# RMS normalisation of rows with gain, followed by a matrix product

A Trainium2 kernel in Tile, and a series of changes to it. Each change is traced through the code, then its result is given.

The kernel treats `x` as 128 tiles of 128 rows: SP loads stretches of tiles into two `xt` buffers, ACT squares them into `ssq`, and ACT's square root and DVE's reciprocal give `rstd`. POOL casts tiles to bf16; PE transposes pairs of bf16 as fp32 words into the two one-bank `tp` buffers, DVE copies them into `xT`, and some tiles are turned by DVE `move` blocks into `xTq` instead. PE multiplies by the gamma-scaled bf16 weights into three two-bank accumulators `ops`, ACT (even tiles) and DVE (odd tiles) scale the sums into three `ot` buffers, and SP stores them. All operations are first listed with the named cells that they read and write; `Order.emit` then issues them inside one critical section, deriving every semaphore wait from those cells and from what each engine already knows. Each transfer has its own semaphore there, and SP finally waits for the stores that nothing else awaited.

## The reference

~~~python
import numpy as np
def setup_inputs():
    batch, seq, dim, out_dim = 16, 1024, 512, 768
    return {
        "x": np.random.randn(batch, seq, dim).astype(np.float32),
        "gamma": np.ones(dim, dtype=np.float32),
        "weight": np.random.randn(dim, out_dim).astype(np.float32) * 0.1,
        "eps": np.float32(1e-5),
    }
def reference(x: np.ndarray, gamma: np.ndarray, weight: np.ndarray,
              eps: float) -> np.ndarray:
    rms = np.sqrt(np.mean(x ** 2, axis=-1, keepdims=True) + eps)
    x_norm = x / rms * gamma
    return np.matmul(x_norm, weight).astype(np.float32)
import numpy as _np_drawn
_drawn = setup_inputs
def setup_inputs():
    _np_drawn.random.seed(186132697)
    return _drawn()
~~~

## The kernel

This version passes the check below.

~~~python
from contextlib import ExitStack
import concourse.bass as bass
import concourse.tile as tile
from concourse import bass_utils, mybir
from concourse._compat import with_exitstack
from concourse import _compat as _cc
_cc.warn_once_per_call_stack = lambda *a, **k: None
if hasattr(_cc, "log"):
    _cc.log.warn_once_per_call_stack = lambda *a, **k: None
F32 = mybir.dt.float32
BF16 = mybir.dt.bfloat16
AF = mybir.ActivationFunctionType
P = 128
WIDE = 512
class Order:
    def __init__(self, tc):
        self.tc, self.ops = tc, []
    def add(self, proc, engine, issue, reads=(), writes=()):
        self.ops.append((proc, engine, issue, list(reads), list(writes)))
    def transfer(self, engine, issue, reads=(), writes=()):
        self.add(None, engine, issue, reads, writes)
    def emit(self):
        nc = self.tc.nc
        streams = {id(e): n for n, e in enumerate((nc.tensor, nc.vector, nc.scalar, nc.gpsimd, nc.sync))}
        writer, readers = {}, {}
        known = [dict() for _ in streams]
        clocks, needs, place = [], [], []
        count = [0] * len(streams)
        for n, (proc, engine, _, reads, writes) in enumerate(self.ops):
            at = streams[id(engine)]
            if proc is None:
                me, turn = ("transfer", n), 1
            else:
                count[at] += 1
                me, turn = at, count[at]
            written = {writer[cell] for cell in reads + writes if cell in writer}
            read = {d for cell in writes for d in readers.get(cell, ())}
            need = []
            for d in sorted(written | read, reverse=True):
                who, when = place[d]
                if who == me and (engine is nc.tensor or d not in written):
                    continue
                if known[at].get(who, 0) < when:
                    need.append(d)
                    for k, v in clocks[d].items():
                        known[at][k] = max(known[at].get(k, 0), v)
            clock = dict(known[at])
            clock[me] = turn
            place.append((me, turn))
            clocks.append(clock)
            needs.append(need)
            for cell in reads:
                readers.setdefault(cell, []).append(n)
            for cell in writes:
                writer[cell], readers[cell] = n, []
        awaited = {d for need in needs for d in need}
        last = [n for n, (me, _) in enumerate(place) if not isinstance(me, int) and n not in awaited]
        sems, marks, done = {}, {}, {}
        for n in sorted(awaited | set(last)):
            me = place[n][0]
            if me not in sems:
                sems[me] = self.tc.alloc_semaphore(f"done{len(sems)}")
            done[me] = done.get(me, 0) + (1 if isinstance(me, int) else 16)
            marks[n] = (sems[me], done[me])
        for n, (proc, engine, issue, _, _) in enumerate(self.ops):
            for d in needs[n]:
                engine.wait_ge(*marks[d])
            ins = issue()
            if n in marks:
                ins.then_inc(marks[n][0], 1 if isinstance(place[n][0], int) else 16)
        for n in last:
            nc.sync.wait_ge(*marks[n])
@with_exitstack
def kernel_body(
    ctx: ExitStack,
    tc: tile.TileContext,
    x: bass.AP,
    gamma: bass.AP,
    weight: bass.AP,
    eps: float,
    out: bass.AP,
):
    nc = tc.nc
    PE, DVE, ACT, POOL, SP = nc.tensor, nc.vector, nc.scalar, nc.gpsimd, nc.sync
    order = Order(tc)
    def run(engine, issue, reads=(), writes=()):
        order.add(1, engine, issue, reads, writes)
    x = x.flatten_outer_dims()
    out = out.flatten_outer_dims()
    N, D = x.shape
    _, O = out.shape
    K = D // P
    NT = N // P
    NP = NT // 2
    XG, OG = 16, 8
    AHEAD = 20
    def stretches(group, parts):
        first, size, i = {}, {}, 0
        for g in range(NT // group):
            for n in parts.get(g, [group]):
                for t in range(i, i + n):
                    first[t], size[t] = i, n
                i += n
        return first, size
    last = NT // OG - 1
    x_first, x_size = stretches(XG, {0: [2, 2, 4, 8], **{g: [8, 8] for g in (1, 2, 5, 6, 7)}})
    o_first, o_size = stretches(OG, {0: [2, 2, 4], 1: [4, 4], last: [4, 4]})
    def rows(ap, i, n):
        base, t = (x_first[i], x_size[i]) if i < XG else (i - i % XG, XG)
        return ap[base * P:(base + t) * P, :].rearrange("(p t) d -> p t d", t=t)[:, i - base:i - base + n, :]
    def sb(name, shape, dtype):
        return nc.alloc_sbuf_tensor(name, shape, dtype).ap()
    g_row = sb("g_row", [2, P, 2], F32)
    w_f32 = sb("w_f", [P, K, O], F32)
    w_bf = sb("w_bf", [P, K, O], BF16)
    warm = sb("warm", [P, WIDE], BF16)
    eps_sb = sb("eps_sb", [P, 1], F32)
    ident_f = sb("ident_f", [P, P], F32)
    g_sb = sb("g_sb", [P, 2, 2], F32)
    xt = [sb(f"xt{n}", [P, XG, D], F32) for n in range(2)]
    xb = [sb(f"xb{n}", [P, 8, D], BF16) for n in range(2)]
    jk = [sb(f"jk{n}", [P, D], BF16) for n in range(2)]
    xT = [sb(f"xT{n}", [P, 2, 2, P, 2], BF16) for n in range(4)]
    xq = [sb(f"xq{n}", [P, 4, D], BF16) for n in range(2)]
    xTq = [sb(f"xTq{n}", [P, 4, 2, P, 2], BF16) for n in range(2)]
    ot = [sb(f"ot{n}", [P, OG, O], F32) for n in range(3)]
    ssq = sb("ssq", [P, NT], F32)
    rms = sb("rms", [P, NT], F32)
    rstd = sb("rstd", [P, NT], F32)
    psum = nc.alloc_psum_tensor("ps", [P, 8 * WIDE], F32).ap()
    ops = [psum[:, 2 * WIDE * n:2 * WIDE * (n + 1)] for n in range(3)]
    tp = [psum[:, WIDE * n:WIDE * (n + 1)].rearrange("p (t h m) -> p t h m", t=2, h=2) for n in (6, 7)]
    def cells(name, slot, i, n=1):
        return [(name, slot, t) for t in range(i, i + n)]
    def x_of(i, n=1):
        return xt[i // XG % 2][:, i % XG:i % XG + n, :], cells("x", i // XG % 2, i % XG, n)
    def load(i):
        dst, to = x_of(i, x_size[i])
        order.transfer(SP, lambda: SP.dma_start(out=dst, in_=rows(x, i, x_size[i])), writes=to)
    starts = [i for i in range(NT) if x_first[i] == i]
    def load_until(i):
        while starts and starts[0] < i:
            load(starts.pop(0))
    def cast(i, n=1):
        src, of = x_of(i, n)
        s = i // 8 % 2
        run(POOL, lambda: POOL.tensor_copy(out=xb[s][:, i % 8:i % 8 + n, :], in_=src), of, cells("xb", s, i % 8, n))
    squares = [0]
    def square(i):
        src, of = x_of(i)
        j = squares[0] % 2
        squares[0] += 1
        run(ACT, lambda: ACT.activation(out=jk[j], in_=src[:, 0, :], func=AF.Square, accum_out=ssq[:, i:i + 1]),
            of, [("jk", j), ("ssq", i)])
    def root(i, n):
        s = slice(i, i + n)
        run(ACT, lambda: ACT.activation(out=rms[:, s], in_=ssq[:, s], func=AF.Sqrt, scale=1.0 / D, bias=eps_sb),
            [("ssq", t) for t in range(i, i + n)] + ["eps"], [("rms", i)])
        run(DVE, lambda: DVE.reciprocal(out=rstd[:, s], in_=rms[:, s]), [("rms", i)],
            [("rstd", t) for t in range(i, i + n)])
    def norms(i, n):
        for t in range(n):
            square(i + t)
        root(i, n)
    NORM_GROUPS = [(5, 2), (7, 4)] + [(f, 4) for f in range(11, NP - 5, 4)] + [(NP - 5, 5)]
    norm_end = {f + s - 1: (2 * f, 2 * s) for f, s in NORM_GROUPS}
    norm_turns = {3: [5], 4: [6], 5: [7, 8], 6: [9, 10], **{j: [j + 4] for j in range(7, NP - 6)}, NP - 6: [NP - 2, NP - 1]}
    def norms_of_group(j):
        square(2 * j)
        square(2 * j + 1)
        if j in norm_end:
            root(*norm_end[j])
    def transpose_word(j, t, h):
        s = j // 4 % 2
        words = xb[s].rearrange("p a d -> p (a d)").bitcast(F32)
        lo = (j % 4 * 2 + t) * (D // 2) + h * P
        run(PE, lambda: PE.transpose(out=tp[j % 2][:, t, h, :], in_=words[:, lo:lo + P], identity=ident_f),
            cells("xb", s, j % 4 * 2 + t) + ["ident"], [("tp", j % 2)])
    xT_of = {}
    def evac(j, t=0, n=2):
        src = tp[j % 2].rearrange("p t h m -> p t (h m)").bitcast(BF16)
        dst = xT[j % 4].rearrange("p t h m c -> p t (h m c)")
        run(DVE, lambda: DVE.tensor_copy(out=dst[:, t:t + n, :], in_=src[:, t:t + n, :]),
            [("tp", j % 2)], cells("xT", j % 4, t, n))
        for a in range(t, t + n):
            xT_of[2 * j + a] = (xT[j % 4][:, a], ("xT", j % 4, a))
    def transpose_tile(i):
        for h in range(2):
            transpose_word(i // 2, i % 2, h)
        evac(i // 2, i % 2, 1)
    B = 32
    quad_moves = []
    def quad_of(j):
        return j // 2 if (2 * j) % XG >= XG - 4 and 2 * j >= XG else None
    def cast_quad(q):
        src, of = x_of(4 * q, 4)
        s = 4 * q // XG % 2
        run(POOL, lambda: POOL.tensor_copy(out=xq[s], in_=src), of, [("xq", s)])
        for t in range(4):
            xT_of[4 * q + t] = (xTq[s][:, t], ("xTq", s))
        words = xq[s].rearrange("p t d -> p (t d)").bitcast(F32).rearrange("p (a w) -> p a w", w=P)
        turned = xTq[s].rearrange("p t h m c -> p (t h m c)").bitcast(F32).rearrange("p (a m) -> p a m", m=P)
        for tokens in range(0, P, B):
            for features in range(0, P, B):
                quad_moves.append((turned[features:features + B, :, tokens:tokens + B],
                                   words[tokens:tokens + B, :, features:features + B], s))
    def move(dst, src, s):
        run(DVE, lambda: DVE.transpose(out=dst, in_=src), [("xq", s)], [("xTq", s)])
    def move_quad(n):
        for _ in range(min(n, len(quad_moves))):
            move(*quad_moves.pop(0))
    def scale(engine, dst, src, r, reads, writes):
        if engine is ACT:
            run(ACT, lambda: ACT.mul(out=dst, in_=src, mul=r), reads, writes)
        else:
            run(DVE, lambda: DVE.tensor_single_scalar(out=dst, in_=src, scalar=r, op=mybir.AluOpType.mult), reads, writes)
    turns = iter(range(NT + 1))
    def accumulator():
        return next(turns) % 3
    def store(i):
        first, n = o_first[i], o_size[i]
        s = first // OG % 3
        if i == first + n - 1:
            src = ot[s][:, first % OG:first % OG + n, :]
            order.transfer(SP, lambda: SP.dma_start(out=rows(out, first, n), in_=src), reads=cells("ot", s, first % OG, n))
    def hold(lhsT, cell):
        run(PE, lambda: PE.ldweights(lhsT), [cell])
    def product(dst, lhsT, rhs, start, stop, reads, writes):
        run(PE, lambda: PE.add_instruction(mybir.InstMatmult(
            name=nc.get_next_instruction_name(), engine=mybir.EngineType.PE,
            ins=[PE.lower_ap(rhs), PE.lower_ap(lhsT)], outs=[PE.lower_ap(dst)],
            start_tensor_calc=start, stop_tensor_calc=stop, tile_size=(P, P), tile_position=(0, 0), ldweights=False)),
            reads, writes)
    def matmuls(i, a, ks, feed=None):
        block, cell = xT_of[i]
        for k in ks:
            lhsT = block[:, k // 2, :, k % 2]
            hold(lhsT, cell)
            for half, lo, hi in ((0, 0, WIDE), (1, WIDE, O)):
                product(ops[a][:, lo:hi], lhsT, w_bf[:, k, lo:hi], k == 0, k == K - 1,
                        [cell, ("w", k, half)], [("ops", a, half)])
            if feed:
                feed()
    def finish_tile(i, a, engine):
        s = i // OG % 3
        scale(engine, ot[s][:, i % OG, :], ops[a][:, :O], rstd[:, i:i + 1],
              [("ops", a, 0), ("ops", a, 1), ("rstd", i)], [("ot", s, i % OG)])
        store(i)
    def feeder(pairs, gaps, alone=False):
        queue = [(j, t, h) for j in pairs for t in range(2) for h in range(2)]
        calls = iter(gaps)
        def feed():
            for _ in range(next(calls)):
                j, t, h = queue.pop(0)
                transpose_word(j, t, h)
                if alone and h == 1:
                    evac(j, t, 1)
                elif (t, h) == (1, 1):
                    evac(j)
        return feed
    order.transfer(ACT, lambda: ACT.dma_start(out=g_row, in_=gamma.rearrange("(h w c) -> h w c", w=P, c=2)), writes=["g_row"])
    run(ACT, lambda: ACT.preload_act_table(AF.Sqrt))
    wv = weight.rearrange("(h w c) o -> w h (c o)", w=P, c=2)
    def load_weights(h):
        order.transfer(SP, lambda: SP.dma_start(out=w_f32[:, 2 * h:2 * h + 2, :].rearrange("p c o -> p (c o)"), in_=wv[:, h, :]),
                       writes=[("w_f", 2 * h), ("w_f", 2 * h + 1)])
    load_until(2)
    load_weights(0)
    load_weights(1)
    load_until(2 * XG)
    run(DVE, lambda: DVE.memset(warm, 0.0), [], ["warm"])
    run(DVE, lambda: DVE.memset(eps_sb, float(eps)), [], ["eps"])
    run(POOL, lambda: POOL.memset(ident_f, 0.0), [], ["ident"])
    run(POOL, lambda: POOL.affine_select(out=ident_f, in_=ident_f, compare_op=mybir.AluOpType.not_equal, fill=1.0, base=0,
                                         pattern=[[-1, P]], channel_multiplier=1), ["ident"], ["ident"])
    spare = accumulator()
    def warm_up(n):
        hold(warm[:, :P], "warm")
        for _ in range(n):
            product(ops[spare][:, :WIDE], warm[:, :P], warm, True, True, ["warm"], [("ops", spare, 0)])
    def weights(k, engine, lo=0, hi=O):
        halves = [half for half in range(2) if lo <= half * WIDE < hi]
        scale(engine, w_bf[:, k, lo:hi], w_f32[:, k, lo:hi], g_sb[:, k % 2, k // 2:k // 2 + 1],
              [("w_f", k), "g"], [("w", k, half) for half in halves])
    def turn_gamma(c):
        run(PE, lambda: PE.transpose(out=tp[0][:, 0, 0, 2 * c:2 * c + 2], in_=g_row[:, :, c], identity=ident_f[:2, :2]),
            ["g_row", "ident"], [("tp", 0)])
    warm_up(6)
    for c in range(2):
        turn_gamma(c)
    run(DVE, lambda: DVE.tensor_copy(out=g_sb.rearrange("p c h -> p (c h)"), in_=tp[0][:, 0, 0, :4]), [("tp", 0)], ["g"])
    cast(0)
    cast(1)
    cast(2, 2)
    norms(0, 2)
    warm_up(4)
    transpose_tile(0)
    transpose_tile(1)
    warm_up(2)
    weights(0, DVE, 0, WIDE)
    weights(0, DVE, WIDE, O)
    weights(1, ACT)
    acc = [accumulator() for _ in range(2)]
    for i in range(2):
        matmuls(i, acc[i], [0, 1])
    weights(2, DVE)
    weights(3, ACT)
    norms(2, 2)
    cast(4, 2)
    matmuls(0, acc[0], [2, 3])
    finish_tile(0, acc[0], ACT)
    matmuls(1, acc[1], [2, 3], feeder([1], [2, 2], alone=True))
    finish_tile(1, acc[1], DVE)
    cast(6, 2)
    mid, one, two, both = ([0, 0, 1, 1, 0, 1, 1, 0], [1, 1, 0, 1, 1, 0, 0, 0], [1, 0, 1, 0, 1, 0, 1, 0],
                           [1, 1, 1, 1, 1, 1, 1, 1])
    for j in range(1, NP):
        load_until((2 * j + AHEAD + XG - 1) // XG * XG)
        if j in (1, 2):
            cast(4 * j + 4, 4)
        elif j % 8 == 4 and j + 4 < NP:
            cast(2 * j + 8, 8)
        elif j % 8 == 6 and j + 2 < NP:
            cast(2 * j + 12, 4)
        if (2 * j + 2) % XG == 0 and 2 * j + 2 < NT:
            cast_quad((2 * j + 2 + XG - 4) // 4)
        elif 2 * j >= XG:
            move_quad(3)
        if j < 4:
            norms(2 * j + 2, 2)
        for pair in norm_turns.get(j, []):
            norms_of_group(pair)
        if j < 3:
            feed = feeder([j + 1], mid if j == 1 else one, alone=j == 1)
        elif j == 3:
            feed = feeder([4, 5], both)
        elif j + 2 < NP and quad_of(j + 2) is None:
            feed = feeder([j + 2], two)
        else:
            feed = None
        for i, engine in ((2 * j, ACT), (2 * j + 1, DVE)):
            a = accumulator()
            matmuls(i, a, range(K), feed)
            finish_tile(i, a, engine)
    with tc.tile_critical():
        order.emit()
_INS = ['x', 'gamma', 'weight', 'eps']
_OUTS = [((16, 1024, 768), 'float32')]
_NUMBERS = {'eps': 9.999999747378752e-06}
def kernel(**inputs):
    import numpy as _np
    import concourse.bacc as _bacc
    import concourse.tile as _tile
    from concourse import mybir as _mybir
    from concourse.bass_utils import run_bass_kernel_spmd as _run
    nc = _bacc.Bacc("TRN2", target_bir_lowering=False, num_devices=1)
    arrays, args = {}, []
    for name in _INS:
        if name in _NUMBERS:
            args.append(_NUMBERS[name])
            continue
        a = _np.ascontiguousarray(inputs[name])
        if a.dtype.kind in "iu":
            a = a.astype(_np.int64)
        arrays[f"in_{name}_dram"] = a
        args.append(nc.dram_tensor(f"in_{name}_dram", a.shape, _mybir.dt.from_np(a.dtype), kind="ExternalInput").ap())
    for i, (shape, dtype) in enumerate(_OUTS):
        dt = _mybir.dt.from_np(_np.dtype(dtype))
        args.append(nc.dram_tensor(f"out_{i}_dram", shape, dt, kind="ExternalOutput").ap())
    with _tile.TileContext(nc) as tc:
        kernel_body(tc, *args)
    r = _run(nc, [arrays], core_ids=[0])
    got = tuple(r.results[0][f"out_{i}_dram"] for i in range(len(_OUTS)))
    return got[0]
~~~

## The check

Each version is built for the chip and then run in the instruction-level simulator with its race detector on. The run must end, and the outputs must be finite and agree with the reference within bounds. A version can fail by a data race (a PSUM bank conflict among them), a semaphore race, a deadlock, NaN or inf, wrong values, a read of memory that it has not written, or a refusal by the build. The simulator fills memory that was never written with NaN and refuses most reads of bytes that still belong to an earlier tile. Tile gives a tile its slot at its first write; tiles of one tag take their slots in the order in which the code first writes them, while other ready work may be reordered; a deadlock over slots is found when the kernel is built.

## Change 1, to the kernel above

~~~diff
--- before.py
+++ after.py
@@ -33,12 +33,18 @@
             else:
                 count[at] += 1
                 me, turn = at, count[at]
-            written = {writer[cell] for cell in reads + writes if cell in writer}
-            read = {d for cell in writes for d in readers.get(cell, ())}
+            deps = set()
+            for cell in reads:
+                if cell in writer:
+                    deps.add(writer[cell])
+            for cell in writes:
+                deps.update(readers.get(cell, ()))
+                if cell in writer:
+                    deps.add(writer[cell])
             need = []
-            for d in sorted(written | read, reverse=True):
+            for d in sorted(deps, reverse=True):
                 who, when = place[d]
-                if who == me and (engine is nc.tensor or d not in written):
+                if who == me and not any(writer.get(cell) == d for cell in reads):
                     continue
                 if known[at].get(who, 0) < when:
                     need.append(d)
~~~

`Order.emit` now builds its dependencies as one set and skips a same-engine dependency unless the earlier operation wrote a cell the later one reads. Two things are to be checked: whether same-engine rewrites, such as `square` into `jk`, are ordered without a semaphore wait, and whether a reader of `xTq` that waits on the last `move` is thereby behind all the earlier ones.

`square` picks its buffer by `j = squares[0] % 2`, so `square(12)` rewrites the `jk` buffer that `square(10)` wrote. `jk` cells occur only in writes, so `any(writer.get(cell) == d for cell in reads)` is false and the dependency is skipped. ACT otherwise learns of its own progress from `root`, which reads `ssq`, and through its waits on PE and DVE, which by `square(12)` report only ACT operations older than `square(9)`. Up to tile 9 a `root` lies between two uses of one buffer. In turn `j == 3`, `root(8, 2)` waits for `square(9)`; squares 10 and 11 follow without a root, because `norm_end` has pair 6 and not pair 5. In turn `j == 4`, `square(12)` comes before `root(10, 4)`, so ACT is ordered only through `square(9)`. Its write to `jk0` is unordered against that of `square(10)`.

Each `move` writes `("xTq", s)`, and a reader waits for the last of them. All run on DVE, a strict FIFO with one pipeline, and write disjoint blocks, so the last one's completion covers the earlier ones. This place holds.

No line reads `jk`, so a chip would lose no value. The race detector's rule on unordered writes is what breaks.

Verdict: it fails with a data race.

Result: the version failed with a data race.

~~~text
RaceCondition: Single-core race (core 0)
WRITE(jk0) without proper synchronization with prior op WRITE(jk0) which is Activation instruction #22, but this WRITE is only synchronized with Activation instructions through #20.
Prior Instruction I-289 : ACT Activation out=[dt.bfloat16@jk0_set:[[512, 128], [1, 512]], dt.float32@ssq_set+10:[[128, 128], [1, 1]]] in=[dt.float32@xt0_set+5120:[[8192, 128], [1, 512]], 0, 1, 0] func=ActivationFunctionType.Square 
Current Instruction I-339 : ACT Activation out=[dt.bfloat16@jk0_set:[[512, 128], [1, 512]], dt.float32@ssq_set+12:[[128, 128], [1, 1]]] in=[dt.float32@xt0_set+6144:[[8192, 128], [1, 512]], 0, 1, 0] func=ActivationFunctionType.Square 
~~~

## Change 2, to the kernel above

~~~diff
--- before.py
+++ after.py
@@ -175,13 +175,13 @@
         words = xb[s].rearrange("p a d -> p (a d)").bitcast(F32)
         lo = (j % 4 * 2 + t) * (D // 2) + h * P
         run(PE, lambda: PE.transpose(out=tp[j % 2][:, t, h, :], in_=words[:, lo:lo + P], identity=ident_f),
-            cells("xb", s, j % 4 * 2 + t) + ["ident"], [("tp", j % 2)])
+            cells("xb", s, j % 4 * 2 + t) + ["ident"], [("tp", j % 2, t, h)])
     xT_of = {}
     def evac(j, t=0, n=2):
         src = tp[j % 2].rearrange("p t h m -> p t (h m)").bitcast(BF16)
         dst = xT[j % 4].rearrange("p t h m c -> p t (h m c)")
         run(DVE, lambda: DVE.tensor_copy(out=dst[:, t:t + n, :], in_=src[:, t:t + n, :]),
-            [("tp", j % 2)], cells("xT", j % 4, t, n))
+            [("tp", j % 2, a, h) for a in range(t, t + n) for h in range(2)], cells("xT", j % 4, t, n))
         for a in range(t, t + n):
             xT_of[2 * j + a] = (xT[j % 4][:, a], ("xT", j % 4, a))
     def transpose_tile(i):
@@ -284,11 +284,11 @@
               [("w_f", k), "g"], [("w", k, half) for half in halves])
     def turn_gamma(c):
         run(PE, lambda: PE.transpose(out=tp[0][:, 0, 0, 2 * c:2 * c + 2], in_=g_row[:, :, c], identity=ident_f[:2, :2]),
-            ["g_row", "ident"], [("tp", 0)])
+            ["g_row", "ident"], [("tp", 0, 0, 0)])
     warm_up(6)
     for c in range(2):
         turn_gamma(c)
-    run(DVE, lambda: DVE.tensor_copy(out=g_sb.rearrange("p c h -> p (c h)"), in_=tp[0][:, 0, 0, :4]), [("tp", 0)], ["g"])
+    run(DVE, lambda: DVE.tensor_copy(out=g_sb.rearrange("p c h -> p (c h)"), in_=tp[0][:, 0, 0, :4]), [("tp", 0, 0, 0)], ["g"])
     cast(0)
     cast(1)
     cast(2, 2)
~~~

The single `tp` cell per transpose bank becomes one cell per `(t, h)` quarter, in `transpose_word`, `evac`, `turn_gamma` and the copy into `g_sb`. Two things are to be checked: whether each `evac` and the `g_sb` copy wait for every transpose they read, and whether PE and DVE stay off one `tp` bank at the same time when `evac` takes one tile.

`evac` now reads two cells per tile, and each is written by one `transpose_word`; PE matmuls finish in program order, so the wait for the later transpose covers both. The `g_sb` copy reads `("tp", 0, 0, 0)`, which both `turn_gamma` calls write, and its wait on the second covers the first. Readers therefore wait for all their inputs.

`tp[0]` is 512 fp32 columns, exactly bank 6, on all 128 partitions. `transpose_tile(0)` writes quarters `(0, 0)` and `(0, 1)`, then `evac(0, 0, 1)` reads those two on DVE. `transpose_tile(1)` follows on PE and writes quarters `(1, 0)` and `(1, 1)`. Those cells have had no reader, so `readers.get(cell, ())` is empty and PE does not wait for the copy. DVE in turn waits only for the first two transposes.

PE can thus write the second half of bank 6 while DVE reads the first half. The Trainium skill's PSUM page states that two engines on one bank and quadrant collide even at disjoint columns. The two accesses are unordered, and this is a race.

Verdict: it fails with a data race.

Result: the version failed with a data race.

~~~text
PsumBankConflict: PSUM bank conflict (core 0): DVE READ(ps) and the earlier PE WRITE(ps) both use PSUM bank 6, partitions 0-31, and nothing orders them: the earlier instruction is PE instruction #18 and engine DVE is only synchronized with PE instructions through #16. Two engines may not access one 2048-byte PSUM bank within the same 32-partition quadrant at the same time, reads included and whether or not their bytes overlap (here partitions 0-127 on PE and 0-127 on DVE): the bank is one single-ported RAM per partition and the hardware does not arbitrate. On trn2 the NEFF runs to completion and NRT reports TRAINIUM_NC_ERROR_TYPE_PSUM_COLLISION (NRT_EXEC_COMPLETED_WITH_ERR, code 1004), a colliding read can return corrupted data and a colliding Activation or DVE write is mostly dropped; measured for every pairing of a PE write, an Activation read or write and a DVE read or write in one block, clean across quadrants and across banks. Order the two with a semaphore wait, or put them on different banks. (neuron-cc's scheduler fences such pairs, in a pass concourse does not run; Tile serializes the accesses to each PSUM bank.)
[cut]
~~~

## Change 3, to the kernel above

This one passes the check and is taken as given; some later changes start from it.

~~~diff
--- before.py
+++ after.py
@@ -24,7 +24,7 @@
         streams = {id(e): n for n, e in enumerate((nc.tensor, nc.vector, nc.scalar, nc.gpsimd, nc.sync))}
         writer, readers = {}, {}
         known = [dict() for _ in streams]
-        clocks, needs, place = [], [], []
+        clocks, needs, place, slot_of, slots = [], [], [], {}, []
         count = [0] * len(streams)
         for n, (proc, engine, _, reads, writes) in enumerate(self.ops):
             at = streams[id(engine)]
@@ -44,6 +44,13 @@
                     need.append(d)
                     for k, v in clocks[d].items():
                         known[at][k] = max(known[at].get(k, 0), v)
+            if proc is None:
+                free = [k for k, d in enumerate(slots) if known[at].get(("transfer", d), 0)]
+                if free:
+                    slots[free[0]] = n
+                else:
+                    slots.append(n)
+                slot_of[n] = ("slot", slots.index(n))
             clock = dict(known[at])
             clock[me] = turn
             place.append((me, turn))
@@ -56,20 +63,20 @@
         awaited = {d for need in needs for d in need}
         last = [n for n, (me, _) in enumerate(place) if not isinstance(me, int) and n not in awaited]
         sems, marks, done = {}, {}, {}
-        for n in sorted(awaited | set(last)):
-            me = place[n][0]
-            if me not in sems:
-                sems[me] = self.tc.alloc_semaphore(f"done{len(sems)}")
-            done[me] = done.get(me, 0) + (1 if isinstance(me, int) else 16)
-            marks[n] = (sems[me], done[me])
+        for n in range(len(self.ops)):
+            me = slot_of.get(n, place[n][0])
+            if n in slot_of or n in awaited:
+                if me not in sems:
+                    sems[me] = self.tc.alloc_semaphore(f"done{len(sems)}")
+                done[me] = done.get(me, 0) + (16 if n in slot_of else 1)
+                marks[n] = (sems[me], done[me])
         for n, (proc, engine, issue, _, _) in enumerate(self.ops):
             for d in needs[n]:
                 engine.wait_ge(*marks[d])
             ins = issue()
             if n in marks:
-                ins.then_inc(marks[n][0], 1 if isinstance(place[n][0], int) else 16)
-        for n in last:
-            nc.sync.wait_ge(*marks[n])
+                ins.then_inc(marks[n][0], 16 if n in slot_of else 1)
+        return [marks[n] for n in last]
 @with_exitstack
 def kernel_body(
     ctx: ExitStack,
@@ -170,18 +177,21 @@
         square(2 * j + 1)
         if j in norm_end:
             root(*norm_end[j])
+    def bank(j, t):
+        return (j + t) % 2 if j < 3 else j % 2
     def transpose_word(j, t, h):
-        s = j // 4 % 2
+        s, b = j // 4 % 2, bank(j, t)
         words = xb[s].rearrange("p a d -> p (a d)").bitcast(F32)
         lo = (j % 4 * 2 + t) * (D // 2) + h * P
-        run(PE, lambda: PE.transpose(out=tp[j % 2][:, t, h, :], in_=words[:, lo:lo + P], identity=ident_f),
-            cells("xb", s, j % 4 * 2 + t) + ["ident"], [("tp", j % 2)])
+        run(PE, lambda: PE.transpose(out=tp[b][:, t, h, :], in_=words[:, lo:lo + P], identity=ident_f),
+            cells("xb", s, j % 4 * 2 + t) + ["ident"], [("tp", b)])
     xT_of = {}
     def evac(j, t=0, n=2):
-        src = tp[j % 2].rearrange("p t h m -> p t (h m)").bitcast(BF16)
+        b = bank(j, t)
+        src = tp[b].rearrange("p t h m -> p t (h m)").bitcast(BF16)
         dst = xT[j % 4].rearrange("p t h m c -> p t (h m c)")
         run(DVE, lambda: DVE.tensor_copy(out=dst[:, t:t + n, :], in_=src[:, t:t + n, :]),
-            [("tp", j % 2)], cells("xT", j % 4, t, n))
+            [("tp", b)], cells("xT", j % 4, t, n))
         for a in range(t, t + n):
             xT_of[2 * j + a] = (xT[j % 4][:, a], ("xT", j % 4, a))
     def transpose_tile(i):
@@ -243,8 +253,9 @@
                 feed()
     def finish_tile(i, a, engine):
         s = i // OG % 3
+        before = [("ot", s, i % OG - 1)] if i == o_first[i] + o_size[i] - 1 else []
         scale(engine, ot[s][:, i % OG, :], ops[a][:, :O], rstd[:, i:i + 1],
-              [("ops", a, 0), ("ops", a, 1), ("rstd", i)], [("ot", s, i % OG)])
+              [("ops", a, 0), ("ops", a, 1), ("rstd", i)] + before, [("ot", s, i % OG)])
         store(i)
     def feeder(pairs, gaps, alone=False):
         queue = [(j, t, h) for j in pairs for t in range(2) for h in range(2)]
@@ -293,7 +304,7 @@
     cast(1)
     cast(2, 2)
     norms(0, 2)
-    warm_up(4)
+    warm_up(2)
     transpose_tile(0)
     transpose_tile(1)
     warm_up(2)
@@ -343,7 +354,10 @@
             matmuls(i, a, range(K), feed)
             finish_tile(i, a, engine)
     with tc.tile_critical():
-        order.emit()
+        left = order.emit()
+    with tc.tile_critical():
+        for sem, count in left:
+            SP.wait_ge(sem, count)
 _INS = ['x', 'gamma', 'weight', 'eps']
 _OUTS = [((16, 1024, 768), 'float32')]
 _NUMBERS = {'eps': 9.999999747378752e-06}
~~~

## Change 4, on top of change 3

~~~diff
--- before.py
+++ after.py
@@ -63,20 +63,19 @@
         awaited = {d for need in needs for d in need}
         last = [n for n, (me, _) in enumerate(place) if not isinstance(me, int) and n not in awaited]
         sems, marks, done = {}, {}, {}
-        for n in range(len(self.ops)):
-            me = slot_of.get(n, place[n][0])
-            if n in slot_of or n in awaited:
-                if me not in sems:
-                    sems[me] = self.tc.alloc_semaphore(f"done{len(sems)}")
-                done[me] = done.get(me, 0) + (16 if n in slot_of else 1)
-                marks[n] = (sems[me], done[me])
+        for n in sorted(awaited | set(last)):
+            me = place[n][0]
+            if me not in sems:
+                sems[me] = self.tc.alloc_semaphore(f"done{len(sems)}")
+            done[me] = done.get(me, 0) + (1 if isinstance(me, int) else 16)
+            marks[n] = (sems[me], done[me])
         for n, (proc, engine, issue, _, _) in enumerate(self.ops):
             for d in needs[n]:
                 engine.wait_ge(*marks[d])
             ins = issue()
             if n in marks:
                 ins.then_inc(marks[n][0], 16 if n in slot_of else 1)
-        return [marks[n] for n in last]
+        return [marks[n] for n in last if n < len(self.ops) - 1], self.ops[-1][2]
 @with_exitstack
 def kernel_body(
     ctx: ExitStack,
@@ -110,8 +109,8 @@
                 i += n
         return first, size
     last = NT // OG - 1
-    x_first, x_size = stretches(XG, {0: [2, 2, 4, 8], **{g: [8, 8] for g in (1, 2, 5, 6, 7)}})
-    o_first, o_size = stretches(OG, {0: [2, 2, 4], 1: [4, 4], last: [4, 4]})
+    x_first, x_size = stretches(XG, {0: [2, 2, 4, 8], **{g: [8, 8] for g in range(1, NT // XG)}})
+    o_first, o_size = stretches(OG, {0: [2, 2, 4], 1: [4, 4], last - 1: [4, 4], last: [4, 2, 2]})
     def rows(ap, i, n):
         base, t = (x_first[i], x_size[i]) if i < XG else (i - i % XG, XG)
         return ap[base * P:(base + t) * P, :].rearrange("(p t) d -> p t d", t=t)[:, i - base:i - base + n, :]
@@ -354,10 +353,16 @@
             matmuls(i, a, range(K), feed)
             finish_tile(i, a, engine)
     with tc.tile_critical():
-        left = order.emit()
-    with tc.tile_critical():
+        left, last_store = order.emit()
+    with tc.tile_critical() as others:
         for sem, count in left:
-            SP.wait_ge(sem, count)
+            ACT.wait_ge(sem, count)
+    behind = SP.nop().ins
+    ordered = mybir.DependencyInfo(mybir.DependencyClass.NoSync, mybir.DependencyReason.SCHED_ONLY)
+    tc.add_manual_dep(behind, others.name, ordered)
+    ins = last_store().ins
+    tc.add_manual_dep(ins, behind.name, ordered)
+    tc.declare_no_dep(ins, others, reason="ScalarE only waits for the stores ahead of the last")
 _INS = ['x', 'gamma', 'weight', 'eps']
 _OUTS = [((16, 1024, 768), 'float32')]
 _NUMBERS = {'eps': 9.999999747378752e-06}
~~~

Transfers get their own semaphores again, some loads and stores are split further, ACT waits on `left`, and `last_store` is called after `order.emit()` behind an SP `nop`. Two things are to be checked: whether the final store is issued exactly once between the loop over `self.ops` and the `last_store()` call, and whether that store follows the last `ot` writes and completes before the kernel ends.

The loop in `emit` still runs over all of `self.ops`. Its last entry is the store added by `finish_tile(127, ...)`, for tiles 126 and 127 under `last: [4, 2, 2]`. There are 43 transfers and four computing engines, so 47 semaphores are taken and this store owns `done46`. `self.ops[-1][2]` is the same `issue`, and `last_store()` calls it again, so the same 256 rows of `out` are written twice.

`left` drops that entry by `if n < len(self.ops) - 1`, so ACT never waits for `done46`; no other instruction does, and nothing else shows that the first copy has landed when the second is issued. The edges around `SP.nop()` are `NoSync` and carry no wait. The Trainium skill's DMA page states that two transfers on one queue are not ordered in their writes; only the completion semaphore orders them. The two writes of `out` race. Both carry the same `ot` bytes, so the values would agree on a chip.

The copies do follow the `ot` writes, because SP waited for the last scaling before the first copy. That copy's `done46` is awaited by nobody up to the end, and the second copy is issued before the end is reached.

Verdict: it fails with a data race.

Result: the version failed with a data race.

~~~text
RaceCondition: Single-core race (core 0)
WRITE(out_0_dram) without proper synchronization with prior op WRITE(out_0_dram) that updates done46 to 16, but this WRITE only waited on done46 >= 0. Both are SDMA packets (numbered per (queue, engine) ring, over the whole run, in the order their producers registered them): prior is packets on HWDGE queue of SP (qSPDynamicHW) engines 0,1,2,3,4,5,6,7,8,9,10,11,12,13,14,15 (#41 on engine 0); current is packets on HWDGE queue of SP (qSPDynamicHW) engines 0,1,2,3,4,5,6,7,8,9,10,11,12,13,14,15 (#42 on engine 0): same ring (engine 0), but no packet from #41 up to (not including) #42 carries DMB or  [cut]
[cut]
~~~

## Change 5, on top of change 3

~~~diff
--- before.py
+++ after.py
@@ -61,7 +61,8 @@
             for cell in writes:
                 writer[cell], readers[cell] = n, []
         awaited = {d for need in needs for d in need}
-        last = [n for n, (me, _) in enumerate(place) if not isinstance(me, int) and n not in awaited]
+        seen = {who for clock in known for who in clock}
+        last = [n for n, (me, _) in enumerate(place) if me not in seen and not isinstance(me, int)]
         sems, marks, done = {}, {}, {}
         for n in range(len(self.ops)):
             me = slot_of.get(n, place[n][0])
@@ -70,13 +71,13 @@
                     sems[me] = self.tc.alloc_semaphore(f"done{len(sems)}")
                 done[me] = done.get(me, 0) + (16 if n in slot_of else 1)
                 marks[n] = (sems[me], done[me])
-        for n, (proc, engine, issue, _, _) in enumerate(self.ops):
+        for n, (proc, engine, issue, _, _) in enumerate(self.ops[:-1]):
             for d in needs[n]:
                 engine.wait_ge(*marks[d])
             ins = issue()
             if n in marks:
                 ins.then_inc(marks[n][0], 16 if n in slot_of else 1)
-        return [marks[n] for n in last]
+        return [marks[n] for n in last if n < len(self.ops) - 1], self.ops[-1][2]
 @with_exitstack
 def kernel_body(
     ctx: ExitStack,
@@ -110,8 +111,8 @@
                 i += n
         return first, size
     last = NT // OG - 1
-    x_first, x_size = stretches(XG, {0: [2, 2, 4, 8], **{g: [8, 8] for g in (1, 2, 5, 6, 7)}})
-    o_first, o_size = stretches(OG, {0: [2, 2, 4], 1: [4, 4], last: [4, 4]})
+    x_first, x_size = stretches(XG, {0: [2, 2, 4, 8], **{g: [8, 8] for g in range(1, NT // XG)}})
+    o_first, o_size = stretches(OG, {0: [2, 2, 4], 1: [4, 4], last - 1: [4, 4], last: [4, 2, 2]})
     def rows(ap, i, n):
         base, t = (x_first[i], x_size[i]) if i < XG else (i - i % XG, XG)
         return ap[base * P:(base + t) * P, :].rearrange("(p t) d -> p t d", t=t)[:, i - base:i - base + n, :]
@@ -353,11 +354,13 @@
             a = accumulator()
             matmuls(i, a, range(K), feed)
             finish_tile(i, a, engine)
-    with tc.tile_critical():
-        left = order.emit()
-    with tc.tile_critical():
-        for sem, count in left:
-            SP.wait_ge(sem, count)
+    with tc.manual_schedule(engines={mybir.EngineType.SP}):
+        with tc.tile_critical():
+            left, last_store = order.emit()
+        last_store()
+        with tc.tile_critical():
+            for sem, count in left:
+                SP.wait_ge(sem, count)
 _INS = ['x', 'gamma', 'weight', 'eps']
 _OUTS = [((16, 1024, 768), 'float32')]
 _NUMBERS = {'eps': 9.999999747378752e-06}
~~~

`emit` leaves out the final operation and returns it as `last_store`, called between two critical sections under `tc.manual_schedule`; `last` is chosen by `seen`, and some loads and stores are split. Two things are to be checked: whether `last_store` waits for the `ot` writes it reads without its entry in `needs`, and whether every store missing from `left` is otherwise known complete at the end.

`self.ops[:-1]` leaves out one entry, the store of tiles 126 and 127, and `last_store()` issues it once. That call stands outside both critical sections, so it is an ordinary scheduled instruction whose accesses are tracked and whose semaphores are generated. It reads `ot[0]`, which the first section writes as one unit, so it is made to wait for that section's scalings. Its mark in `marks` is the last of its slot and is dropped by `if n < len(self.ops) - 1`, so no count depends on an increment that never comes.

There are 22 stores. `seen` collects every transfer in some engine's final `known`, and an entry arrives there only through a wait that the engine issued, direct or through an operation that had waited. Sixteen stores are in it, because later tiles rewrite their `ot` cells. The others begin at tiles 104, 112, 116, 120, 124 and 126.

`left` holds the first five of these, and SP waits for each in the second section. The sixth is the separately tracked `last_store`, so every store is known complete.

Verdict: it passes the check.

Result: the version passed the check.

## Change 6, on top of change 3

~~~diff
--- before.py
+++ after.py
@@ -63,13 +63,12 @@
         awaited = {d for need in needs for d in need}
         last = [n for n, (me, _) in enumerate(place) if not isinstance(me, int) and n not in awaited]
         sems, marks, done = {}, {}, {}
-        for n in range(len(self.ops)):
-            me = slot_of.get(n, place[n][0])
-            if n in slot_of or n in awaited:
-                if me not in sems:
-                    sems[me] = self.tc.alloc_semaphore(f"done{len(sems)}")
-                done[me] = done.get(me, 0) + (16 if n in slot_of else 1)
-                marks[n] = (sems[me], done[me])
+        for n in sorted(awaited | set(last)):
+            me = place[n][0]
+            if me not in sems:
+                sems[me] = self.tc.alloc_semaphore(f"done{len(sems)}")
+            done[me] = done.get(me, 0) + (1 if isinstance(me, int) else 16)
+            marks[n] = (sems[me], done[me])
         for n, (proc, engine, issue, _, _) in enumerate(self.ops):
             for d in needs[n]:
                 engine.wait_ge(*marks[d])
~~~

The loop that fills `marks` again gives each transfer its own semaphore by `place` instead of one per slot, while `slot_of` still selects the increment. Two things are to be checked: whether the amount passed to `then_inc` agrees with the count stored in `marks` for every operation, and whether the semaphores allocated for all transfers and engines fit the number available.

`slot_of` is filled exactly where `proc is None`, and in the same case `me` becomes `("transfer", n)`. So `16 if n in slot_of else 1` and `1 if isinstance(me, int) else 16` split the operations alike. `marks` covers `awaited | set(last)`, and `last` takes every transfer that is not awaited, so each transfer has a mark. Its semaphore is its own, with the single count 16, and one increment of 16 is attached. An engine's awaited operations count 1, 2, 3 in program order, one increment each. Stored counts and increments agree.

The transfers are gamma, two weight loads, 16 loads of `x` and 20 stores, 39 in all. PE, DVE, ACT and POOL add one semaphore each; SP runs no counted operation. That is 43, where the Trainium skill's overview gives a core 256 and the scheduler's own vector clock takes 27.

The second critical section waits for the four stores in `left`, each on its own semaphore at 16. With one transfer per semaphore, no increment of another can fill a count.

Verdict: it passes the check.

Result: the version passed the check.

## Change 7, to the kernel above

~~~diff
--- before.py
+++ after.py
@@ -24,7 +24,7 @@
         streams = {id(e): n for n, e in enumerate((nc.tensor, nc.vector, nc.scalar, nc.gpsimd, nc.sync))}
         writer, readers = {}, {}
         known = [dict() for _ in streams]
-        clocks, needs, place = [], [], []
+        clocks, needs, place, slot_of, slots = [], [], [], {}, []
         count = [0] * len(streams)
         for n, (proc, engine, _, reads, writes) in enumerate(self.ops):
             at = streams[id(engine)]
@@ -44,6 +44,13 @@
                     need.append(d)
                     for k, v in clocks[d].items():
                         known[at][k] = max(known[at].get(k, 0), v)
+            if proc is None:
+                free = [k for k, d in enumerate(slots) if known[at].get(("transfer", d), 0)]
+                if free:
+                    slots[free[0]] = n
+                else:
+                    slots.append(n)
+                slot_of[n] = ("slot", slots.index(n))
             clock = dict(known[at])
             clock[me] = turn
             place.append((me, turn))
@@ -67,9 +74,8 @@
                 engine.wait_ge(*marks[d])
             ins = issue()
             if n in marks:
-                ins.then_inc(marks[n][0], 1 if isinstance(place[n][0], int) else 16)
-        for n in last:
-            nc.sync.wait_ge(*marks[n])
+                ins.then_inc(marks[n][0], 16 if n in slot_of else 1)
+        return [marks[n] for n in last]
 @with_exitstack
 def kernel_body(
     ctx: ExitStack,
@@ -293,7 +299,7 @@
     cast(1)
     cast(2, 2)
     norms(0, 2)
-    warm_up(4)
+    warm_up(2)
     transpose_tile(0)
     transpose_tile(1)
     warm_up(2)
~~~

`emit` assigns transfer slots but keeps per-transfer semaphores, returns the closing marks instead of waiting on them, and the middle `warm_up` shrinks from four products to two. Two things are to be checked: whether the stores listed in `last` are complete at the kernel's end when `kernel_body` discards the returned list, and whether each increment taken from `slot_of` matches the count in `marks`.

`last` holds the transfers that no operation awaits. The `ot` buffers rotate over three groups of eight tiles, so the stores of tiles 104–111, 112–119, 120–123 and 124–127 are never followed by a rewrite of their cells. The old closing loop made SP wait for them. Now `return [marks[n] for n in last]` hands the marks back, and `kernel_body` still reads only `order.emit()`, so no `wait_ge` names them.

There are 39 transfers and four computing engines, hence `done0` to `done42` in order of first use, and these four stores own `done39` to `done42`. In this kernel the landing of these four stores shows only in their semaphores; that an SP instruction was issued says nothing about it. The increments of `done39`, from the store of tiles 104–111, are therefore unordered against the clearing of the semaphores at the kernel's tail.

The increments themselves agree with the counts: `slot_of` has exactly the transfers, and each mark of a transfer is 16 on its own semaphore. The missing wait is what remains, and the rows of `out` are not held to have landed either.

Verdict: it fails with a semaphore race.

Result: the version failed with a semaphore race.

~~~text
SemaphoreRace: Pool (I-3154) clears semaphore 139:done39 from 16 to 0 but is not ordered after these increments of it, which may then land after it:
  SP (I-2776) (incremented it to 16)
~~~

## Change 8, on top of change 5

~~~diff
--- before.py
+++ after.py
@@ -354,13 +354,8 @@
             a = accumulator()
             matmuls(i, a, range(K), feed)
             finish_tile(i, a, engine)
-    with tc.manual_schedule(engines={mybir.EngineType.SP}):
-        with tc.tile_critical():
-            left, last_store = order.emit()
-        last_store()
-        with tc.tile_critical():
-            for sem, count in left:
-                SP.wait_ge(sem, count)
+    with tc.tile_critical():
+        order.emit()
 _INS = ['x', 'gamma', 'weight', 'eps']
 _OUTS = [((16, 1024, 768), 'float32')]
 _NUMBERS = {'eps': 9.999999747378752e-06}
~~~

The manual schedule, the `last_store()` call and the SP waits on `left` are replaced by a single critical section that calls `order.emit()` and ignores its result. Two things are to be checked: whether every row of `out` is written when `emit` loops over `self.ops[:-1]`, and whether the stores returned in `left` are complete before the kernel ends.

`emit` loops over `self.ops[:-1]` and returns the omitted store as a callable. `kernel_body` now reads only `order.emit()`, so nothing issues that store. It covers tiles 126 and 127, and their 256 rows of `out` stay unwritten. This is a fault of the values, seen when the outputs are compared after the run.

The marks in `left` are dropped as well. Five issued stores are in no engine's `known`: those that begin at tiles 104, 112, 116, 120 and 124. No later tile rewrites their `ot` cells, and no `wait_ge` names their counts. Slot 0, whose semaphore is `done0`, carries gamma and then the stores that begin at tiles 0, 24, 48, 72, 96 and 120. Its seventh transfer is thus the unawaited store of tiles 120–123.

That transfer adds its 16 to `done0` with nothing ordering it before the tail, where the semaphores are cleared. An increment can land after the clear. The race arises while the kernel still runs, so it is met before the missing rows are compared.

Verdict: it fails with a semaphore race.

Result: the version failed with a semaphore race.

~~~text
SemaphoreRace: Pool (I-3156) clears semaphore 100:done0 from 112 to 0 but is not ordered after these increments of it, which may then land after it:
  SP (I-3051) (incremented it to 112)
~~~

## Change 9, to the kernel above

~~~diff
--- before.py
+++ after.py
@@ -33,12 +33,18 @@
             else:
                 count[at] += 1
                 me, turn = at, count[at]
-            written = {writer[cell] for cell in reads + writes if cell in writer}
-            read = {d for cell in writes for d in readers.get(cell, ())}
+            deps = set()
+            for cell in reads:
+                if cell in writer:
+                    deps.add(writer[cell])
+            for cell in writes:
+                deps.update(readers.get(cell, ()))
+                if cell in writer:
+                    deps.add(writer[cell])
             need = []
-            for d in sorted(written | read, reverse=True):
+            for d in sorted(deps, reverse=True):
                 who, when = place[d]
-                if who == me and (engine is nc.tensor or d not in written):
+                if who == me and not any(writer.get(cell) == d for cell in reads):
                     continue
                 if known[at].get(who, 0) < when:
                     need.append(d)
@@ -175,7 +181,7 @@
         words = xb[s].rearrange("p a d -> p (a d)").bitcast(F32)
         lo = (j % 4 * 2 + t) * (D // 2) + h * P
         run(PE, lambda: PE.transpose(out=tp[j % 2][:, t, h, :], in_=words[:, lo:lo + P], identity=ident_f),
-            cells("xb", s, j % 4 * 2 + t) + ["ident"], [("tp", j % 2)])
+            cells("xb", s, j % 4 * 2 + t) + ["ident"], [("tp", j % 2, t, h)])
     xT_of = {}
     def evac(j, t=0, n=2):
         src = tp[j % 2].rearrange("p t h m -> p t (h m)").bitcast(BF16)
@@ -284,11 +290,11 @@
               [("w_f", k), "g"], [("w", k, half) for half in halves])
     def turn_gamma(c):
         run(PE, lambda: PE.transpose(out=tp[0][:, 0, 0, 2 * c:2 * c + 2], in_=g_row[:, :, c], identity=ident_f[:2, :2]),
-            ["g_row", "ident"], [("tp", 0)])
+            ["g_row", "ident"], [("tp", 0, 0, 0)])
     warm_up(6)
     for c in range(2):
         turn_gamma(c)
-    run(DVE, lambda: DVE.tensor_copy(out=g_sb.rearrange("p c h -> p (c h)"), in_=tp[0][:, 0, 0, :4]), [("tp", 0)], ["g"])
+    run(DVE, lambda: DVE.tensor_copy(out=g_sb.rearrange("p c h -> p (c h)"), in_=tp[0][:, 0, 0, :4]), [("tp", 0, 0, 0)], ["g"])
     cast(0)
     cast(1)
     cast(2, 2)
~~~

`emit` skips same-engine dependencies other than reads of written cells, and `transpose_word`, `turn_gamma` and the `g_sb` copy use `tp` cells per `(t, h)`, while `evac` keeps its old cell. Two things are to be checked: whether same-engine rewrites of `jk` need no wait, and whether the cell that `evac` reads orders it after the transposes and before the bank's next writes.

`jk` cells are only written, so the new test skips ACT's dependency on itself there. `square(12)` reuses the buffer of `square(10)`, and the last `root` before it waited only for `square(9)`. Those two writes are unordered, but they come in turns `j == 3` and `j == 4`, the second of them after seven tiles have been multiplied.

`evac` reads `("tp", j % 2)`. `transpose_word` now writes `("tp", j % 2, t, h)` and `turn_gamma` writes `("tp", 0, 0, 0)`, so the cell that `evac` reads has no writer and gives no wait. DVE's only knowledge of PE at `evac(0, 0, 1)` is the second `turn_gamma`, learned by the `g_sb` copy. `transpose_tile(0)` and `transpose_tile(1)` issue four transposes after that, all into `tp[0]`, which is bank 6. The last two write cells without a reader, so PE does not wait for the copy either.

DVE reads bank 6 and PE writes it with no order in either direction, a collision whether or not the columns overlap. It stands ahead of tile 0's first matmul, so it is met before `jk`.

Verdict: it fails with a data race.

Result: the version failed with a data race.

~~~text
PsumBankConflict: PSUM bank conflict (core 0): DVE READ(ps) and the earlier PE WRITE(ps) both use PSUM bank 6, partitions 0-31, and nothing orders them: the earlier instruction is PE instruction #18 and engine DVE is only synchronized with PE instructions through #9. Two engines may not access one 2048-byte PSUM bank within the same 32-partition quadrant at the same time, reads included and whether or not their bytes overlap (here partitions 0-127 on PE and 0-127 on DVE): the bank is one single-ported RAM per partition and the hardware does not arbitrate. On trn2 the NEFF runs to completion and NRT reports TRAINIUM_NC_ERROR_TYPE_PSUM_COLLISION (NRT_EXEC_COMPLETED_WITH_ERR, code 1004), a colliding read can return corrupted data and a colliding Activation or DVE write is mostly dropped; measured for every pairing of a PE write, an Activation read or write and a DVE read or write in one block, clean across quadrants and across banks. Order the two with a semaphore wait, or put them on different banks. (neuron-cc's scheduler fences such pairs, in a pass concourse does not run; Tile serializes the accesses to each PSUM bank.)
[cut]
~~~
